# A change to a kernel

A Trainium2 kernel in raw Bass. Each change is traced through the code before it is run; then its result is given, and at the end why.

## The inputs

From the reference program:

~~~python
D_MODEL = 1024
BATCH = 1
SEQ = 256
DEPTH = 2
GRID_W = 64
HEAD_DIM = 64
NA_HEADS = (D_MODEL // 2) // HEAD_DIM
GQA_Q_HEADS = (D_MODEL // 2) // HEAD_DIM
GQA_KV_HEADS = GQA_Q_HEADS // 4
NA_KH_MAX = 8
NA_KW = 16
ROPE_THETA = 10000.0
Q_BLOCK = 128
NA_WIDTH = NA_HEADS * HEAD_DIM
GQA_WIDTH = GQA_Q_HEADS * HEAD_DIM
KV_WIDTH = GQA_KV_HEADS * HEAD_DIM
MIX_WIDTH = NA_WIDTH + GQA_WIDTH
IN_SPLITS = [NA_WIDTH, NA_WIDTH, NA_WIDTH, GQA_WIDTH, KV_WIDTH, KV_WIDTH]
IN_WIDTH = sum(IN_SPLITS)
IN_SPLIT_POINTS = [int(p) for p in np.cumsum(IN_SPLITS)[:-1]]
MEM_LEN = 256
MEM_HEADS = 4
MEM_HEAD_DIM = 128
MEM_WIDTH = MEM_HEADS * MEM_HEAD_DIM
D_FF = ((8 * D_MODEL // 3 + 127) // 128) * 128
CONV_W = 3
EPS = 1e-6
NEG_INF = -1e30
SSD_HEADS = 16
SSD_HEAD_DIM = 64
SSD_WIDTH = SSD_HEADS * SSD_HEAD_DIM
SSD_GROUPS = 4
SSD_STATE = 128
CONV_K = 4
SSD_CHUNK = 128
CONV_DIM = SSD_WIDTH + 2 * SSD_GROUPS * SSD_STATE
ATT_HEADS = 16
ATT_HEAD_DIM = 64
BAND_BLOCK = 128
def setup_inputs(seed=0):
    out = dict(first_inputs(seed))
    for name, value in second_inputs(seed + 1).items():
        if name != "x":
            out[name + "_2"] = value
    return out
def setup_inputs(seed=0):
    import zlib
    import numpy as np
    out = dict(_drawn_inputs(seed))
    spreads = {}
    factors = {'norm_mix': 4.271,
     'gqa_q_norm': 8.0,
     'gqa_k_norm': 8.0,
     'norm_mem_q': 8.0,
     'norm_mem_kv': 7.56,
     'ffn1_norm_2': 4.058,
     'd_skip_2': 37.256,
     'ssd_norm_2': 12.816,
     'q_norm_2': 22.08,
     'k_norm_2': 77.141,
     'ffn2_norm_2': 5.913,
     'conv_b_2': 3.253,
     'dt_bias_2': 2.711,
     'a_log_2': 3.3}
    for name, (base, spread) in spreads.items():
        noise = np.random.default_rng([zlib.crc32(name.encode()), seed]).standard_normal(out[name].shape)
        drawn = base * np.exp(spread * noise) if base else spread * noise
        out[name] = __import__('jax').numpy.asarray(drawn.astype(out[name].dtype))
    for name, factor in factors.items():
        out[name] = (out[name] * factor).astype(out[name].dtype)
    return out
~~~

## The kernel

This version passes the check below. Parts that the changes do not touch are left out, as marked.

~~~python
from contextlib import ExitStack
import numpy as np
import concourse.bass as bass
from concourse import mybir
F32 = mybir.dt.float32
FR = mybir.dt.float32r
I32 = mybir.dt.int32
ALU = mybir.AluOpType
ACT = mybir.ActivationFunctionType
AX = mybir.AxisListType
DEPTH = 2
S = 256
KD = 8
FF = 22
EPS = 1e-6
RAWS = 5
HS = 4
AHEAD = 3
# ... lines 19 to 33 left out
        self.sem, self.n, self.at = None, 0, {}
# ... lines 35 to 37 left out
    def then_inc(self, sig, *keys):
        sig.n += sig.step
        for k in keys:
            sig.at[k] = sig.n
        if self.ins is not None:
            self.ins.then_inc(sig.sem, sig.step)
class Queue:
    def __init__(self, eng=None):
        self.eng, self.reached = eng, {}
        self.half = 0
    def wait_ge(self, sig, key=None):
        if self.eng is None:
            return
        v = sig.n if key is None else sig.at[key]
        if v > self.reached.get(sig.name, 0):
            self.reached[sig.name] = v
            self.eng.wait_ge(sig.sem, v)
    def dma(self, dst, src):
        return Issued(self.eng and self.eng.dma_start(dst, src))
    def mm(self, o, l, r, first, last, share=False):
        return Issued(self.eng and self.eng.matmul(o, l, r, start=first, stop=last, skip_group_check=share))
    def turn(self, o, i, ident):
        return Issued(self.eng and self.eng.transpose(o, i, ident))
    def act(self, f, o, i, scale=1.0, bias=0.0, acc=None):
        if self.eng is None:
            return Issued(None)
        if f is ACT.Copy:
            return Issued(self.eng.activation(o, i, f, scale=scale))
        if acc is None:
            return Issued(self.eng.activation(o, i, f, bias=bias, scale=scale))
        return Issued(self.eng.activation(o, i, f, bias=bias, scale=scale, accum_out=acc))
    def tt(self, o, a, b, op):
        return Issued(self.eng and self.eng.tensor_tensor(o, a, b, op))
    def ts(self, o, a, s1, s2, o0, o1=None):
        if self.eng is None:
            return Issued(None)
        if o1 is None:
            return Issued(self.eng.tensor_scalar(o, a, s1, None, o0))
        return Issued(self.eng.tensor_scalar(o, a, s1, s2, o0, o1))
    def stt(self, o, a, s, b, o0, o1):
        return Issued(self.eng and self.eng.scalar_tensor_tensor(out=o, in0=a, scalar=s, in1=b, op0=o0, op1=o1))
# ... lines 79 to 88 left out
class Steps:
# ... lines 90 to 96 left out
    def rest(self):
        for _ in self.gen:
            pass
def build(nc, x, mem, wts, wdt, bias, par, cst, gf, out):
    with ExitStack() as ctx:
# ... lines 102 to 111 stand in the diff
        TMP = sb("TMP", [128, 5144])
        SQ = sb("SQ", [128, 4, 256])
        SS = sb("SS", [128, 16])
        M = sb("M", [128, 12288])
        CST = sb("CST", [128, C_N])
        PAR = sb("PAR", [128, P_N])
        RB = sb("RB", [128, S])
# ... lines 119 to 126 left out
        def signal(name, step=1):
            signals.append(Signal(name, step))
            return signals[-1]
# ... lines 130 to 135 left out
        tile, summed, spread, scored, turned, weighed, ssd = (
            signal(n) for n in ("tile", "summed", "spread", "scored", "turned", "weighed", "ssd"))
        hi, ahi, squared, aout, exped, ready = (
            signal(n) for n in ("hi", "ahi", "squared", "aout", "exped", "ready"))
# ... lines 140 to 145 stand in the diff
        SIDES = [(HH, HL, 0), (GH, GL, 14)]
        WHOLE = tuple(range(7))
        WT, SCB, TRB, OB, STB = (0, 1, 2), (3, 4), (5,), (6,), (7,)
# ... lines 149 to 151 left out
            return CST[:, C_GAIN + a:C_GAIN + a + 1] if a < P_CW else PAR[:, a:a + 1]
        def smc(a, n):
            return SM[:, a:a + n]
# ... lines 155 to 160 stand in the diff
        def Lw(side, k):
            _, l, o = SIDES[side]
            return l[:, o + k, :]
        def G(side, m):
            if side and m >= 14:
                return HH[:, m - 14, :], HL[:, m - 14, :]
            return GH[:, m, :], GL[:, m, :]
        def G2(side, m):
            if side and m >= 14:
                a, b = HH[:, m - 14:m - 12, :], HL[:, m - 14:m - 12, :]
            else:
                a, b = GH[:, m:m + 2, :], GL[:, m:m + 2, :]
            return a.rearrange("p k s -> p (k s)"), b.rearrange("p k s -> p (k s)")
        def src_t(i):
            return TMP[:, i % 2 * 512:i % 2 * 512 + 512]
        def exp_t(a, i):
            if a[0] == "dil":
                return TMP[:, 1024 + i % 4 * 384:1408 + i % 4 * 384]
            if i % 4 == 3:
                return M[:, 11776:12288]
            return TMP[:, 1024 + i % 4 * 512:1536 + i % 4 * 512]
# ... lines 182 to 204 left out
        def sq_wide(t):
            return TMP[:, t * 512:t * 512 + 512]
        def y_sq(m):
            return sq_t(m)
        def junk(i):
# ... lines 210 to 218 stand in the diff
            o = (3120 if st[0] == "wffn" else 2048) + t * 512
            return TMP[:, o:o + 512]
        NA_RATES = [3, 3, 3] + [1, 1, 0] * 3 + [1, 1, 1]
# ... lines 222 to 224 left out
        DIL_RATES = [1, 1, 1] + [1, 1, 0] * 3 + [0, 1, 0] * 5
        PREP_RATES = [0, 0, 0] + [0, 1, 0] + [1, 1, 0] + [0, 0, 0] + [1, 0, 0] * 5
        DIL_PARTS = [0, 0, 0] + [2, 2, 1] + [1, 1, 0] * 2 + [0, 1, 0] * 5
# ... lines 228 to 235 stand in the diff
        def taps_at(n):
# ... lines 237 to 242 stand in the diff
        R1, FG = smc(486, 4), smc(1004, 8)
        SCQ = SM[:, 540:560].rearrange("p (t n) -> p t n", t=2)
        SCN, SCM = smc(560, 2), smc(562, 2)
        SCL = SM[:, 580:644].rearrange("p (t n) -> p t n", t=2)
# ... lines 247 to 253 left out
        DT, EA, ADT = smc(852, 32), smc(884, 16), smc(900, 32)
# ... lines 255 to 274 left out
        def na_heads(L):
            hs = []
# ... lines 277 to 284 left out
        def gqa_heads(L):
            hs = []
            for h in range(8):
                g, m = h % 2, h // 2
                p0 = 64 * g
                hs.append(dict(q=[GQ[p0:p0 + 64, m, t * 128:t * 128 + 128] for t in range(2)],
                               k=[GK[p0:p0 + 64, :]] * 2,
                               scale=[SCQ[:, t, 2 * m + g:2 * m + g + 1] for t in range(2)], bias=None,
# ... lines 293 to 296 left out
        def mem_heads(L):
            hs = []
            for h in range(4):
                hs.append(dict(q=[MQ[:, h, t * 128:t * 128 + 128] for t in range(2)], k=[MK[:, h, :]] * 2,
                               scale=[SCM[:, t:t + 1] for t in range(2)], bias=None,
# ... lines 302 to 305 left out
        def dil_heads(L):
            hs = []
            for h in range(16):
                p0, m = 64 * (h % 2), h // 2
                hs.append(dict(q=[Q2[p0:p0 + 64, m, t * 128:t * 128 + 128] for t in range(2)],
                               k=[K2[p0:p0 + 64, m, 0:128], K2[p0:p0 + 64, m, :]],
                               scale=[SCL[:, t, 2 * place(m) + h % 2:2 * place(m) + h % 2 + 1] for t in range(2)],
# ... lines 313 to 321 left out
        def pe_program(e):
            holds, order, at = {}, list(range(8)), [0]
            def take(key, allowed):
                b = next(x for x in order if x in allowed)
# ... lines 326 to 332 stand in the diff
                return PS[b]
            def low_of(key):
                return glo if key[0] == "g" else alo
            def turn_x(st, c, by, allowed=WHOLE):
                for k in (4 * c, 4 * c + 2):
                    ps = take(("xt", st, k // 2), allowed)
                    for i in range(4):
                        t, f = i % 2, k + i // 2
                        e.wait_ge(*by(c, t))
                        src = X[:, t, f * 128:f * 128 + 128]
                        m = e.turn(ps[:, i * 128:i * 128 + 128], src, ident)
                    m.then_inc(turned, ("xt", st, k // 2))
            def turn_even(st, c, allowed=WHOLE):
                for k in (4 * c, 4 * c + 2):
                    ps = take(("xt", st, k // 2), allowed)
                    for i in range(4):
                        t, f = i % 2, k % 4 + i // 2
                        e.wait_ge(ready if st[0] == "wffn" else made, (st, c, t))
                        m = e.turn(ps[:, i * 128:i * 128 + 128], even_t(st, c, t)[:, f * 128:f * 128 + 128], ident)
                    m.then_inc(turned, ("xt", st, k // 2))
            def tm_wide(key, acts, ncol, allowed=WHOLE):
                ps = [take((key, t), allowed)[:, 0:ncol] for t in range(2)]
                for i, (ah, al, made_by) in enumerate(acts):
                    h, o = at[0] // 8, at[0] % 8 * 128
                    e.wait_ge(lo, h)
                    e.wait_ge(low_of(made_by), made_by)
                    wh, wl = WH[:, h % HS, o:o + ncol], WL[:, h % HS, o:o + ncol]
                    last = i == len(acts) - 1
                    at[0] += ncol // 128
                    for t in range(2):
# ... lines 363 to 365 left out
                        done = [(key, t)] if last else []
# ... lines 367 to 372 left out
            def fm_four(keys, acts, st, by, allowed=WHOLE):
                ps = [take(k, allowed)[:, 0:S] for k in keys]
                HALF[keys[0], 0] = at[0] // 8
                for part in range(2):
                    for n in range(4):
                        if part == 0 and n == (3 if st and st[0] in ("mq", "ffn") else 2) and st is not None:
                            turn_x(st, 1, by)
                        for i in range(4 * part, 4 * part + 4):
                            ah, al, made_by = acts[i]
                            h, o = at[0] // 8, at[0] % 8 * 128
                            e.wait_ge(lo, "first" if at[0] < 4 else h)
                            e.wait_ge(low_of(made_by), made_by)
# ... lines 385 to 389 left out
                            done = [keys[n]] if i == 7 else []
                            if at[0] % 8 == 0:
                                done.append(("half", h))
                            if done:
                                m.then_inc(tile, *done)
                        HALF[keys[n]] = h
            def fm_tile(key, acts, allowed=WHOLE):
                ps = take(key, allowed)[:, 0:S]
                for i, (ah, al, made_by) in enumerate(acts):
                    h, o = at[0] // 8, at[0] % 8 * 128
                    e.wait_ge(lo, h)
                    e.wait_ge(low_of(made_by), made_by)
                    wh, wl = WH[:, h % HS, o:o + 128], WL[:, h % HS, o:o + 128]
                    last = i == len(acts) - 1
# ... lines 404 to 407 left out
                    done = [key] if last else []
                    if at[0] % 8 == 0:
                        done.append(("half", h))
# ... lines 411 to 416 stand in the diff
                ps = take(key, allowed)
                for t in range(2):
                    m = e.mm(ps[:, t * 128:t * 128 + 128], cols[t], ident, True, True)
                m.then_inc(spread, key)
            def rms_over(st, allowed=WHOLE):
                e.wait_ge(small, ("rx", st))
                put_over(("rb", st), [RX[:, t:t + 1].to_broadcast([128, 128]) for t in range(2)], allowed)
            def residual(name, acts, st=None, allowed=WHOLE, late=None, first=None):
                for c in range(2):
                    for i, _ in enumerate(tm_wide((name, c), acts, 512, allowed if c or first is None else first)):
                        if c == 1 and st is not None and i == turn_at(len(acts)):
                            turn_x(st, 0, lambda c, t: (xnew, (name, c, t)), allowed)
                        if c == 0 and late is not None and i in late:
                            late[i]()
                        yield
            def run(gen):
                for _ in gen:
                    pass
# ... lines 435 to 493 left out
            def block1(L):
# ... lines 495 to 554 left out
                def onward():
                    acts = [(GH[:, m, :], GL[:, m, :], (("na", L), m)) for m in range(4)]
                    yield from residual(("wo1", L), acts, allowed=WT + STB)
                    acts = [(GH[:, m, :], GL[:, m, :], (("gqa", L), m)) for m in range(4, 8)]
# ... lines 559 to 566 left out
                def values():
                    yield from tm_wide(("mv", L), mkv, 512, WT)
                    acts = [(GH[:, m, :], GL[:, m, :], (("mem", L), m)) for m in range(2)]
# ... lines 570 to 573 left out
                acts = [(GH[:, m, :], GL[:, m, :], (("mem", L), m)) for m in range(2, 4)]
# ... lines 575 to 583 left out
                fm_tile(("up", L, 5), ffn, (BANK["up", L, 1],))
                for n in range(6, 2 * FF):
                    fm_tile(("up", L, n), whole)
# ... lines 587 to 611 stand in the diff
                    swiglu("f1", 0, side, lambda c, t: (xnew, (("down", 1), c, t)), ("mix2", 0))
                else:
                    swiglu("f1", 1, side, lambda c, t: (xnew, (("f2", 0, "down"), c, t)), ("mix2", 1))
                mix, whole = acts_of(("mix2", L), side), acts_of(("wmix2", L), 1 - side)
                def turn_qk(b, q, allowed):
                    ps = take(("qkt", L, b, q), allowed)
                    if b in (1, 2):
                        e.wait_ge(scaled, ("k2", L, b, q))
                    else:
                        e.wait_ge(aout, ("qk", L, b))
# ... lines 622 to 624 left out
                    m.then_inc(turned, ("qkt", L, b, q))
# ... lines 626 to 635 left out
                def dt_turn():
                    ps = take(("dtt", L), (6, 7))
                    e.wait_ge(aout, ("dt", L))
# ... lines 639 to 677 left out
                def others():
# ... lines 679 to 682 left out
                    acts = [(GH[:, m, :], GL[:, m, :], (("dil", L), m)) for m in range(8)]
# ... lines 684 to 775 left out
        def act_program(e):
            norms = []
            def highs(key):
                highs_to(min(HALF[key] + AHEAD, 2 * UNITS - 1))
            def highs_to(n):
                while e.half <= n:
                    h = e.half
                    e.wait_ge(raw[h % RAWS], h)
                    if h >= HS:
                        e.wait_ge(tile, ("half", h - HS))
                    e.act(ACT.Copy, WH[:, h % HS, :], RAW[:, h % RAWS, :]).then_inc(hi, h)
                    e.half += 1
            def high_x(st, k, gain, side):
                e.wait_ge(turned, ("xt", st, k // 2))
                e.act(ACT.Copy, H(side, k), bank(("xt", st, k // 2))[:, k % 2 * 256:k % 2 * 256 + 256],
                      scale=gain).then_inc(ahi, (st, k))
# ... lines 792 to 803 left out
            def gained_squares(c):
                for t in range(2):
                    e.wait_ge(made, ("gx", c, t))
                    e.wait_ge(squared)
                    e.act(ACT.Square, junk(t), gate_t(t), acc=SS[:, 4 + 2 * t + c:5 + 2 * t + c]).then_inc(
                        squared, ("gx", c, t))
# ... lines 810 to 829 left out
            def run(gen):
                for _ in gen:
                    pass
# ... lines 833 to 871 left out
                def high(i):
                    e.wait_ge(weighed, (a, i))
                    if two:
                        d = heads[2 * i]["dst"]
                        e.act(ACT.Copy, GH[:, d, :], bank((a, "o", i))[:, 0:256]).then_inc(ahi, (a, d))
                        return
                    for j in (2 * i, 2 * i + 1):
                        d = heads[j]["dst"]
                        e.act(ACT.Copy, GH[:, d, :], bank((a, "o", j))[:, 0:256]).then_inc(ahi, (a, d))
# ... lines 881 to 906 left out
            def block1(L):
# ... lines 908 to 1050 left out
                def identity(n):
# ... lines 1052 to 1060 left out
                    else:
                        e.wait_ge(tile, key)
                        e.act(ACT.Identity, conv_c(n), bank(key)[:, 0:S], scale=w, bias=col(pb + P_CB + ch)).then_inc(
                            ready, ("id", L, n))
                def gate(p):
                    e.wait_ge(made, ("c", L, 2 * p))
                    c = conv_c(2 * p)
                    e.act(ACT.Silu, c, c).then_inc(ready, ("silu", L, 2 * p))
                def high(p):
                    e.wait_ge(made, ("gv", L, p))
                    e.act(ACT.Copy, G(1, p)[0], conv_c(2 * p + 1)).then_inc(ahi, ("g", L, p))
                highs(("up", L, 0))
                e.wait_ge(small, ("rx", ("ffn", L)))
                for c in range(2):
                    for t in range(2):
                        e.act(ACT.Copy, even_t(("wffn", L), c, t), X[:, t, c * 512:c * 512 + 512],
                              scale=RX[:, t:t + 1]).then_inc(ready, (("wffn", L), c, t))
# ... lines 1078 to 1089 left out
                if L + 1 < DEPTH:
                    run(residual(("down", L), FF, ("mix", L + 1), lambda k: col(pb + P1 + P_MIX + k), 1))
                else:
                    run(residual(("down", L), FF, ("f1", 0), lambda k: FG[:, k:k + 1], 1, gained=True))
# ... lines 1094 to 1128 stand in the diff
                def gain1(k):
                    return FG[:, k:k + 1] if L == 0 else col(pb + Q_F1 + k)
                def gain2(k):
# ... lines 1132 to 1135 left out
                e.act(ACT.Copy, WDH[:, :], WD[:, :]).then_inc(ready, ("wdh", L))
                def raw_out(b):
                    for t in range(2):
# ... lines 1139 to 1144 left out
                        if t == 0:
                            i.then_inc(aout, key)
                        else:
                            i.then_inc(aout, key, ("qk", L, b))
                def features(b, q):
                    key = ("qkt", L, b, q)
                    e.wait_ge(turned, key)
                    m = (0, 0, 4, 4)[b] + 2 * q
                    dst = (K2 if b in (1, 2) else Q2)[:, m:m + 2, :].rearrange("p m s -> p (m s)")
                    e.act(ACT.Copy, dst, bank(key)[:, :], scale=col(pb + (Q_KN if b in (1, 2) else Q_QN))).then_inc(
                        aout, key)
                def band(m):
                    key = ("xbc", L, m)
                    e.wait_ge(tile, key)
                    e.act(ACT.Identity, band_t(m), bank(key)[:, 0:S], scale=col(pb + Q_CW + m + 48),
                          bias=col(pb + Q_CB + m)).then_inc(ready, ("band", L, m))
                def silu(m):
# ... lines 1162 to 1282 left out
        def dve_program(e):
            def lows(key):
                lows_to(min(HALF[key] + AHEAD, 2 * UNITS - 1))
            def lows_to(n):
                while e.half <= n:
                    h = e.half
                    e.wait_ge(hi, h)
                    e.tt(WL[:, h % HS, :], RAW[:, h % RAWS, :],
                         WH[:, h % HS, :].bitcast(F32), ALU.subtract).then_inc(lo, h)
                    e.half += 1
# ... lines 1293 to 1345 left out
            def rms_over(st):
                e.wait_ge(spread, ("rb", st))
                e.copy(RB[:, :], bank(("rb", st))[:, 0:S]).then_inc(dout, ("rb", st))
# ... lines 1349 to 1357 left out
            def final_norm(st):
                e.wait_ge(squared, ("gx", 1, 1))
                mean_square(0)
                y = newton(2)
                e.copy(R1[:, 0:2], y).then_inc(small, "r1")
                e.tt(smc(2, 2), y, y, ALU.mult).then_inc(small)
                e.tt(R1[:, 2:4], SS[:, 4:7:2], SS[:, 5:8:2], ALU.add).then_inc(small)
                e.wait_ge(small)
                e.stt(smc(2, 2), smc(2, 2), 1.0 / 1024, R1[:, 2:4], ALU.mult, ALU.mult).then_inc(small)
                e.wait_ge(small)
                e.ts(smc(0, 2), smc(2, 2), EPS, None, ALU.add).then_inc(small)
            def final_norm_end(st):
                y = newton(2)
                e.tt(RX, y, R1[:, 0:2], ALU.mult).then_inc(small, ("rx", st))
            def settle(c, t):
                xs = X[:, t, c * 512:c * 512 + 512]
                e.stt(xs, xs, R1[:, t:t + 1], GF[:, c * 512:c * 512 + 512], ALU.mult, ALU.mult).then_inc(
                    xnew, ("settle", c, t))
# ... lines 1376 to 1407 left out
            def run(gen):
                for _ in gen:
                    pass
            def attention(a, heads, widths, fill, rates, two=True, prep=None):
                n, tot, rate = len(heads) // 2, sum(widths), iter(rates)
                def low(i):
                    for j in ((2 * i + 1,) if two else (2 * i, 2 * i + 1)):
                        d, o = heads[j]["dst"], (a, "o", i if two else j)
                        e.wait_ge(ahi, (a, d))
                        e.tt(GL[:, d, :], bank(o)[:, 0:256], GH[:, d, :].bitcast(F32), ALU.subtract).then_inc(
                            alo, (a, d), o)
# ... lines 1419 to 1471 left out
            def block1(L):
                side = 1 if L else 0
                pb = L * P1
                def gain(k):
                    return col(pb + P_MIX + k)
# ... lines 1477 to 1630 left out
                def taps(n):
# ... lines 1632 to 1635 left out
                    if n < 6:
# ... lines 1637 to 1639 left out
                        e.stt(c, u[:, 2:258], col(w + 88), c, ALU.mult, ALU.add).then_inc(made, ("c", L, n))
                    else:
                        ps = bank(key)
                        e.stt(c[:, 1:S], ps[:, 0:S - 1], col(w), c[:, 1:S], ALU.mult, ALU.add).then_inc(made)
                        e.wait_ge(made)
                        e.stt(c[:, 0:S - 1], ps[:, 1:S], col(w + 88), c[:, 0:S - 1], ALU.mult, ALU.add).then_inc(
                            made, ("c", L, n), key)
                def product(p):
                    c = conv_t(2 * p + 1)[:, 260:516]
                    e.wait_ge(ready, ("silu", L, 2 * p))
                    e.wait_ge(made, ("c", L, 2 * p + 1))
                    e.tt(c, conv_t(2 * p)[:, 260:516], c, ALU.mult).then_inc(made, ("gv", L, p))
                def scaled_tile(n):
                    key = ("up", L, n)
                    e.wait_ge(tile, key)
                    e.tt(conv_t(n)[:, 1:257], bank(key)[:, 0:S], RB[:, :], ALU.mult).then_inc(dout, key)
                e.wait_ge(edged, L)
                for n in range(2 * FF + 5):
# ... lines 1658 to 1669 left out
                    for p in pair_at(n, 1, 1):
                        product(p)
                if L + 1 < DEPTH:
                    run(residual(("down", L), FF, ("mix", L + 1), lambda k: col(pb + P1 + P_MIX + k), 1))
# ... lines 1674 to 1697 stand in the diff
                    gained_x(1)
# ... lines 1699 to 1722 stand in the diff
                def gain1(k):
                    return FG[:, k:k + 1] if L == 0 else col(pb + Q_F1 + k)
                def gain2(k):
# ... lines 1726 to 1735 left out
                e.wait_ge(ready, ("wdh", L))
                e.tt(WDL[:, :], WD[:, :], WDH[:, :].bitcast(F32), ALU.subtract).then_inc(made, ("wdl", L))
                def dt_in_tokens():
# ... lines 1739 to 1744 left out
                    m.then_inc(dout, ("dtt", L))
                    e.wait_ge(dout)
                    e.stt(AB_, X_, -1.0, X_, ALU.mult, ALU.max).then_inc(small, ("ab", L))
                def dt_ratio():
                    e.wait_ge(ready, ("u", L))
                    e.ts(Z_, U_, 2.0, None, ALU.add).then_inc(small)
# ... lines 1751 to 1753 left out
                    e.tt(Z_, U_, Z_, ALU.mult).then_inc(small)
                    e.wait_ge(small)
                    e.tt(Z2_, Z_, Z_, ALU.mult).then_inc(small)
# ... lines 1757 to 1965 left out
            def last_scales(L):
# ... lines 1967 to 1969 left out
                for t in range(2):
                    e.ts(v3[:, t, :], SUMS[:, t, 24:32], RX2[:, t:t + 1], EPS, ALU.mult, ALU.add).then_inc(small)
                y3 = newton(16).rearrange("p (t n) -> p t n", t=2)
                for t in range(2):
                    e.ts(SCL[:, t, 24:32], y3[:, t, :], RX[:, t:t + 1], 0.125, ALU.mult, ALU.mult).then_inc(
# ... lines 1975 to 1980 left out
            e.tt(FG, PAR[:, P_FINAL:P_FINAL + 8], PAR[:, DEPTH * P1 + Q_F1:DEPTH * P1 + Q_F1 + 8], ALU.mult).then_inc(
# ... lines 1982 to 1985 left out
        def pool_program(e):
            def tables(L):
# ... lines 1988 to 1990 left out
                for b, (c, sn) in enumerate(((QC, QS), (KC, KS))):
                    g = cc(C_GR + 128 * L + 64 * b, 64)
                    e.tt(c, cos, g.unsqueeze(1).to_broadcast([128, 2, 64]), ALU.mult)
                    for h in range(2):
                        gh = g.rearrange("p (a r f) -> p a r f", a=2, r=2)[:, :, 1 - h, :]
                        m = e.tt(halves(sn, h), halves(sin, h), gh.unsqueeze(1).to_broadcast([128, 2, 2, 16]), ALU.mult)
                m.then_inc(tabled, L)
            def divide(a, n, widths):
                for j in range(n):
                    den = smc(522 + 4 * (j % 4), 2)
# ... lines 2001 to 2007 stand in the diff
                    e.wait_ge(cst_in, 0)
                else:
                    e.wait_ge(made, ("gk", L - 1))
# ... lines 2011 to 2017 left out
                m.then_inc(edged, L)
                for p in range(FF):
# ... lines 2020 to 2026 stand in the diff
                    for q in range(2):
                        for t in range(2):
                            k = raw_t(b, t)[:, q * 256:q * 256 + 256].rearrange("p (h d) -> p h d", h=4)
                            o = 8 * b + 4 * q
                            by = SCL[:, t, o:o + 4].unsqueeze(2).to_broadcast([128, 4, 64])
                            m = e.tt(k, k, by, ALU.mult)
                        m.then_inc(scaled, ("k2", L, b, q))
                divide(("dil", L), 16, [128, 256])
                for m in range(8):
                    y = XC[:, m, :]
# ... lines 2037 to 2042 stand in the diff
                    e.wait_ge(lo, h - RAWS)
                e.dma(RAW[:, h % RAWS, :], wts[h // 2, :, h % 2 * 1024:h % 2 * 1024 + 1024]).then_inc(raw[h % RAWS], h)
            e.dma(X[:, :, 0:512], x[:, :, 0:512]).then_inc(x_in[0], 0)
# ... lines 2046 to 2072 left out
            for c in range(2):
                for t in range(2):
                    e.wait_ge(xnew, (("f2", DEPTH - 1, "down"), c, t))
# ... lines 2076 to 2086 left out
        def _(e):
            sp_program(Queue(e))
        @block.scalar
        def _(e):
            act_program(Queue(e))
        @block.vector
        def _(e):
            dve_program(Queue(e))
        @block.tensor
        def _(e):
            pe_program(Queue(e))
        @block.gpsimd
        def _(e):
            pool_program(Queue(e))
def by_feature(w):
    k, n = w.shape
    return w.reshape(k // 128, 128, n // 128, 128).transpose(1, 2, 0, 3).reshape(128, -1)
def four_tiles(w):
    return w.reshape(2, 4, 128, 4, 128).transpose(2, 0, 3, 1, 4).reshape(128, -1)
# ... lines 2106 to 2117 stand in the diff
        w = d["w_in"][l]
        gq = w[:, 1536:2048].reshape(1024, 2, 4, 64).transpose(0, 2, 1, 3).reshape(1024, 512)
        hs += [four_tiles(w[:, 0:512]), by_feature(w[:, 512:768]), by_token(w[:, 1024:1536], 512),
# ... lines 2121 to 2125 left out
        hs += [by_token(wo[0:512], 512), by_token(go, 512), four_tiles(d["w_mem_q"][l]), by_token(kv[:, 512:1024], 512),
               by_token(d["w_mem_o"][l][0:256], 512), by_token(d["w_mem_o"][l][256:512], 512)]
        up = d["w_up"][l].reshape(1024, 2, FF, 128).transpose(0, 2, 1, 3).reshape(1024, -1)
# ... lines 2129 to 2135 stand in the diff
            hs += [by_feature(w[:, 1024 + 128 * n:1152 + 128 * n]), wide[:, 512 * n:512 * n + 512]]
# ... lines 2137 to 2143 stand in the diff
    return v.reshape(-1, 128).T
def parameters(d):
    c = []
# ... lines 2147 to 2173 left out
def constants():
# ... lines 2175 to 2181 left out
    for dim in range(64):
        ax, half, f = dim // 32, (dim % 32) // 16, dim % 16
# ... lines 2184 to 2228 left out
~~~

## The check

Each version is built for the chip and then run in the instruction-level simulator with its race detector on. The run must end, and the outputs must be finite and agree with the reference within bounds. A version can fail by a data race, a semaphore race, a deadlock, NaN or inf, wrong values, a read of memory that it has not written, or a refusal by the build. The simulator fills memory that was never written with NaN and refuses most reads of bytes that still belong to an earlier tile.

## Change 1, to the kernel above

~~~diff
--- before.py
+++ after.py
@@ -102,10 +102,10 @@
         def sb(name, shape, dt=F32):
             return ctx.enter_context(nc.sbuf_tensor(name, shape, dt))
         X = sb("X", [128, 2, 1024])
-        HH = sb("HH", [128, KD, S], FR)
-        HL = sb("HL", [128, KD, S], FR)
-        GH = sb("GH", [128, FF, S], FR)
-        GL = sb("GL", [128, FF, S], FR)
+        HX = sb("HX", [128, 2, KD, S], FR)
+        HH, HL = HX[:, 0, :, :], HX[:, 1, :, :]
+        GX = sb("GX", [128, 2, FF, S], FR)
+        GH, GL = GX[:, 0, :, :], GX[:, 1, :, :]
         RAW = sb("RAW", [128, RAWS, 1024])
         WH = sb("WH", [128, HS, 1024], FR)
         WL = sb("WL", [128, HS, 1024], FR)
@@ -140,6 +140,7 @@
         lo, alo, xnew, dout, small, added, made = (
             signal(n) for n in ("lo", "alo", "xnew", "dout", "small", "added", "made"))
         tabled, scaled = signal("tabled"), signal("scaled")
+        joined, gscaled = signal("joined"), signal("gscaled")
         edged, glo = signal("edged"), signal("glo")
         gated = signal("gated")
         BANK, HALF = {}, {}
@@ -155,6 +156,8 @@
         ident = cc(C_ID, 128)
         def bank(key):
             return PS[BANK[key]]
+        def halves_of(side):
+            return HX if side == 0 else GX[:, :, 14:22, :]
         def H(side, k):
             h, _, o = SIDES[side]
             return h[:, o + k, :]
@@ -210,9 +213,9 @@
             return TMP[:, 3072 + i % 2 * 512:3584 + i % 2 * 512]
         def gate_t(t):
             return TMP[:, t * 512:t * 512 + 512]
-        def hid_t(b, t):
-            o = 2048 + (b % 2 * 2 + t) * 512
-            return TMP[:, o:o + 512]
+        def pair_t(n):
+            o = (1024, 1536, 2048, 2560, 4096, 4608)[n // 2 % 6] + n % 2 * 256
+            return TMP[:, o:o + 256]
         def even_t(st, c, t):
             if st[0] == "wffn" and c == 1:
                 return SQ.rearrange("p k s -> p (k s)")[:, t * 512:t * 512 + 512]
@@ -228,8 +231,6 @@
         def place(j):
             return j if j < 4 else j + 8 if j < 8 else j - 4
         SSD_RATE = 1.5
-        def hidden_at(b):
-            return 6 if b == 5 else 3
         def turn_at(n):
             return 0 if n <= 2 else 1 if n <= 4 else 2
         TAPPED = [6, 6, 7, 7, 8, 9, 9, 10, 11, 11, 12, 12, 13, 14] + [d + 1 for d in range(14, 2 * FF)]
@@ -237,6 +238,9 @@
             return [d for d in range(2 * FF) if TAPPED[d] == n]
         def pair_at(n, u, lag):
             return [p for p in range(FF) if TAPPED[2 * p + u] == n - lag]
+        LAG = 8
+        def pair_in(n, lag):
+            return [(n - lag) // 2] if (n - lag) % 2 == 0 and 0 <= (n - lag) // 2 < FF else []
         GF = M[:, 0:1024]
         MEMT = TMP[:, 0:2048].rearrange("p (t d) -> p t d", t=2)
         RX, RX2, RM = smc(480, 2), smc(482, 2), smc(484, 2)
@@ -326,7 +330,7 @@
                 order.remove(b)
                 order.append(b)
                 old = holds.get(b)
-                for by in (aout, dout, alo, xnew, made):
+                for by in (aout, dout, alo, xnew, made, joined):
                     if old in by.at:
                         e.wait_ge(by, old)
                 holds[b], BANK[key] = key, b
@@ -411,6 +415,41 @@
                     if done:
                         m.then_inc(tile, *done)
                 HALF[key] = h
+            def step_halves(ps, both, ah, made_by, first, last):
+                h, o = at[0] // 8, at[0] % 8 * 128
+                e.wait_ge(lo, h)
+                e.wait_ge(low_of(made_by), made_by)
+                e.mm(ps[:, :], WH[:, h % HS, o:o + 128], both, first, False)
+                m = e.mm(ps[:, 0:S], WL[:, h % HS, o:o + 128], ah, False, last)
+                at[0] += 1
+                return h, m
+            def fm_halves(key, acts, xs, allowed=WHOLE):
+                ps = take(key, allowed)
+                for i, (ah, _, made_by) in enumerate(acts):
+                    last = i == len(acts) - 1
+                    h, m = step_halves(ps, xs[:, :, i, :], ah, made_by, i == 0, last)
+                    done = [key] if last else []
+                    if at[0] % 8 == 0:
+                        done.append(("half", h))
+                    if done:
+                        m.then_inc(tile, *done)
+                HALF[key] = h
+            def fm_four_halves(keys, acts, xs, st, by):
+                ps = [take(k, WHOLE) for k in keys]
+                HALF[keys[0], 0] = at[0] // 8
+                for part in range(2):
+                    for n in range(4):
+                        if part == 0 and n == 2:
+                            turn_x(st, 1, by)
+                        for i in range(4 * part, 4 * part + 4):
+                            ah, _, made_by = acts[i]
+                            h, m = step_halves(ps[n], xs[:, :, i, :], ah, made_by, i == 0, i == 7)
+                            done = [keys[n]] if i == 7 else []
+                            if at[0] % 8 == 0:
+                                done.append(("half", h))
+                            if done:
+                                m.then_inc(tile, *done)
+                        HALF[keys[n]] = h
             def acts_of(st, side):
                 return [(H(side, k), Lw(side, k), (st, k)) for k in range(KD)]
             def put_over(key, cols, allowed=WHOLE):
@@ -587,25 +626,15 @@
                 acts = [(*G(1, m), ("g", L, m)) for m in range(FF)]
                 run(residual(("down", L), acts, ("mix", 1) if L == 0 else ("f1", 0)))
             def swiglu(f, L, side, by, st=None):
-                acts = acts_of((f, L), side)
-                def turn_hidden(b):
-                    for m in range(4 * b, min(4 * b + 4, FF), 2):
-                        ps = take((f, L, "ht", m // 2), WHOLE)
-                        for i in range(4):
-                            t, c = i % 2, m % 4 + i // 2
-                            e.wait_ge(dout, ((f, L, "u", b), t))
-                            x = e.turn(ps[:, i * 128:i * 128 + 128], hid_t(b, t)[:, c * 128:c * 128 + 128], ident)
-                        x.then_inc(turned, (f, L, "ht", m // 2))
-                for b in range(6):
-                    ncol = 512 if b < 5 else 256
-                    for i, _ in enumerate(tm_wide((f, L, "g", b), acts, ncol)):
-                        if b == 0 and i == 1:
-                            turn_x((f, L), 1, by)
-                        if b >= 1 and i == hidden_at(b):
-                            turn_hidden(b - 1)
-                    run(tm_wide((f, L, "u", b), acts, ncol))
+                acts, xs = acts_of((f, L), side), halves_of(side)
+                fm_four_halves([(f, L, "t", n) for n in range(4)], acts, xs, (f, L), by)
+                spread_at = 5 if f == "f1" and L == 0 else 4
+                for n in range(4, 2 * FF):
+                    if n == spread_at:
+                        rms_over((f, L))
+                    fm_halves((f, L, "t", n), acts, xs)
                 acts = [(*G(side, m), (f, L, "g", m)) for m in range(FF)]
-                run(residual((f, L, "down"), acts, st, late={8: lambda: turn_hidden(5)}))
+                run(residual((f, L, "down"), acts, st))
             def block2(L):
                 side = 0 if L else 1
                 if L == 0:
@@ -1094,35 +1123,35 @@
             def conv_c(n):
                 return conv_t(n)[:, 260:516]
             def swiglu(f, L, side, gain, then=(), final=False):
-                def hidden(b):
-                    for m in range(4 * b, min(4 * b + 4, FF), 2):
-                        e.wait_ge(turned, (f, L, "ht", m // 2))
-                        e.act(ACT.Copy, G2(side, m)[0], bank((f, L, "ht", m // 2))[:, :]).then_inc(
-                            ahi, (f, L, "g", m), (f, L, "g", m + 1))
-                for b in range(6):
-                    ncol = 512 if b < 5 else 256
-                    for i in range(KD):
-                        highs(((f, L, "g", b), i))
-                        if b == 0 and i == 1:
-                            for k in range(4, 8):
-                                high_x((f, L), k, gain(k), side)
-                            if final:
-                                gained_squares(1)
-                        if b >= 1 and i == hidden_at(b):
-                            hidden(b - 1)
-                    for i in range(KD):
-                        highs(((f, L, "u", b), i))
-                        if i == 0:
-                            if b == 0:
-                                e.wait_ge(small, ("rx", (f, L)))
-                            for t in range(2):
-                                key = ((f, L, "g", b), t)
-                                e.wait_ge(tile, key)
-                                if b >= 1:
-                                    e.wait_ge(dout, ((f, L, "u", b - 1), t))
-                                e.act(ACT.Silu, gate_t(t)[:, 0:ncol], bank(key)[:, 0:ncol],
-                                      scale=RX[:, t:t + 1]).then_inc(aout, key)
-                run(residual((f, L, "down"), FF, *then, late={9: lambda: hidden(5)}))
+                def rest(n):
+                    key = (f, L, "t", n)
+                    e.wait_ge(tile, key)
+                    if n >= 12:
+                        e.wait_ge(alo, (f, L, "g", n // 2 - 6))
+                    e.act(ACT.Copy, pair_t(n), bank(key)[:, S:2 * S]).then_inc(aout, key)
+                def gate(p):
+                    e.wait_ge(gscaled, (f, L, "gate", p))
+                    e.act(ACT.Silu, pair_t(2 * p), pair_t(2 * p)).then_inc(ready, (f, L, "silu", p))
+                def high(p):
+                    e.wait_ge(made, (f, L, "h", p))
+                    e.act(ACT.Copy, G(side, p)[0], pair_t(2 * p + 1)).then_inc(ahi, (f, L, "g", p))
+                highs_to(HALF[(f, L, "t", 0), 0] + AHEAD)
+                for k in range(4, 8):
+                    high_x((f, L), k, gain(k), side)
+                if final:
+                    gained_squares(1)
+                for n in range(2 * FF + LAG):
+                    if n < 2 * FF:
+                        highs((f, L, "t", n))
+                    else:
+                        highs((((f, L, "down"), 0), n - 2 * FF))
+                    for p in pair_in(n, 6):
+                        high(p)
+                    for p in pair_in(n, 3):
+                        gate(p)
+                    if n < 2 * FF:
+                        rest(n)
+                run(residual((f, L, "down"), FF, *then))
             def block2(L):
                 side = 0 if L else 1
                 pb = DEPTH * P1 + L * P2
@@ -1674,24 +1703,19 @@
                 else:
                     run(residual(("down", L), FF, ("f1", 0), lambda k: FG[:, k:k + 1], 1, gained=True))
             def swiglu(f, L, side, gain, then=(), final=False):
-                def hidden(b):
-                    for m in range(4 * b, min(4 * b + 4, FF), 2):
-                        gh, gl = G2(side, m)
-                        e.wait_ge(ahi, (f, L, "g", m))
-                        e.tt(gl, bank((f, L, "ht", m // 2))[:, :], gh.bitcast(F32), ALU.subtract).then_inc(
-                            alo, (f, L, "g", m), (f, L, "g", m + 1), (f, L, "ht", m // 2))
-                def product(b):
-                    ncol = 512 if b < 5 else 256
-                    for t in range(2):
-                        key = ((f, L, "u", b), t)
-                        e.wait_ge(tile, key)
-                        e.wait_ge(aout, ((f, L, "g", b), t))
-                        if b >= 2:
-                            e.wait_ge(turned, (f, L, "ht", 2 * b - 3))
-                        e.stt(hid_t(b, t)[:, 0:ncol], bank(key)[:, 0:ncol], RX[:, t:t + 1], gate_t(t)[:, 0:ncol],
-                              ALU.mult, ALU.mult).then_inc(dout, key)
-                for k in range(2):
-                    lows(((f, L, "g", 0), k))
+                def join(n):
+                    key, u = (f, L, "t", n), pair_t(n)
+                    e.wait_ge(aout, key)
+                    e.tt(u, u, bank(key)[:, 0:S], ALU.add).then_inc(joined, key)
+                def product(p):
+                    e.wait_ge(gscaled, (f, L, "silu", p))
+                    e.wait_ge(joined, (f, L, "t", 2 * p + 1))
+                    e.tt(pair_t(2 * p + 1), pair_t(2 * p + 1), pair_t(2 * p), ALU.mult).then_inc(made, (f, L, "h", p))
+                def low(p):
+                    gh, gl = G(side, p)
+                    e.wait_ge(ahi, (f, L, "g", p))
+                    e.tt(gl, pair_t(2 * p + 1), gh.bitcast(F32), ALU.subtract).then_inc(alo, (f, L, "g", p))
+                lows_to(HALF[(f, L, "t", 0), 0] + AHEAD)
                 for k in range(4, 8):
                     low_x((f, L), k, gain(k), side)
                 if final:
@@ -1699,24 +1723,27 @@
                 else:
                     norm((f, L))
                     e.wait_ge(small)
-                for b in range(6):
-                    for i in range(KD):
-                        lows(((f, L, "g", b), i))
-                        if final and b == 0 and i == 4:
-                            final_norm((f, L))
-                        if final and b == 0 and i == 6:
-                            final_norm_end((f, L))
-                            e.wait_ge(small)
-                        if b >= 1 and i == 0:
-                            product(b - 1)
-                        if b >= 1 and i == hidden_at(b):
-                            hidden(b - 1)
-                    for i in range(KD):
-                        lows(((f, L, "u", b), i))
-                        if final and b == 1 and i % 2 == 1:
-                            settle(i // 4, i // 2 % 2)
-                run(residual((f, L, "down"), FF, *then, scaled=True,
-                             late={0: lambda: product(5), 9: lambda: hidden(5)}))
+                for n in range(2 * FF + LAG):
+                    if 1 <= n <= 2 * FF:
+                        join(n - 1)
+                    if final and n == 0:
+                        final_norm((f, L))
+                    if final and n == 1:
+                        final_norm_end((f, L))
+                        e.wait_ge(small)
+                    if n < 2 * FF:
+                        lows((f, L, "t", n))
+                    else:
+                        lows((((f, L, "down"), 0), n - 2 * FF))
+                    if n == 3:
+                        rms_over((f, L))
+                    if final and 10 <= n < 14:
+                        settle((n - 10) // 2, n % 2)
+                    for p in pair_in(n, 7):
+                        low(p)
+                    for p in pair_in(n, 5):
+                        product(p)
+                run(residual((f, L, "down"), FF, *then, scaled=True))
             def block2(L):
                 side = 0 if L else 1
                 pb = DEPTH * P1 + L * P2
@@ -2001,7 +2028,7 @@
                     e.wait_ge(small, (a, "den", j))
                     for t in range(2):
                         sl = keys_of(widths, t)
-                        m = e.ts(exp_t(a, j)[:, sl], exp_t(a, j)[:, sl], den[:, t:t + 1], None, ALU.mult)
+                        m = e.ts(exp_t(a, j)[:, sl], exp_t(a, j)[:, sl], den[:, t:t + 1], 1.0, ALU.mult, ALU.mult)
                     m.then_inc(scaled, (a, "p", j))
             for L in range(DEPTH):
                 if L == 0:
@@ -2020,7 +2047,19 @@
                     gh, gl = G(1, p)
                     e.wait_ge(ahi, ("g", L, p))
                     e.tt(gl, conv_t(2 * p + 1)[:, 260:516], gh.bitcast(F32), ALU.subtract).then_inc(glo, ("g", L, p))
+            def swiglu(f, L):
+                e.wait_ge(dout, ("rb", (f, L)))
+                for p in range(FF + 1):
+                    if p < FF:
+                        a = pair_t(2 * p)
+                        e.wait_ge(joined, (f, L, "t", 2 * p))
+                        e.tt(a, a, RB[:, :], ALU.mult).then_inc(gscaled, (f, L, "gate", p))
+                    if p >= 1:
+                        a = pair_t(2 * p - 2)
+                        e.wait_ge(ready, (f, L, "silu", p - 1))
+                        e.tt(a, a, RB[:, :], ALU.mult).then_inc(gscaled, (f, L, "silu", p - 1))
             for L in range(DEPTH):
+                swiglu("f1", L)
                 e.wait_ge(small, ("scl", L, 0))
                 for b in (1, 2):
                     e.wait_ge(aout, ("qk", L, b))
@@ -2037,6 +2076,7 @@
                     e.wait_ge(dout, ("z", L, m))
                     e.wait_ge(dout, ("y", L, m))
                     e.tt(y, y, Z[:, m, :], ALU.mult).then_inc(gated, ("yz", L, m))
+                swiglu("f2", L)
         def sp_program(e):
             def half(h):
                 if h >= RAWS:
@@ -2106,12 +2146,9 @@
 def by_token(w, ncol):
     k, n = w.shape
     return w.reshape(k // 128, 128, n // ncol, ncol).transpose(1, 2, 0, 3).reshape(128, -1)
-def hidden_blocks(a, b):
-    out = []
-    for o in range(0, a.shape[1], 512):
-        n = min(512, a.shape[1] - o)
-        out += [by_token(a[:, o:o + n], n), by_token(b[:, o:o + n], n)]
-    return out
+def hidden_pairs(a, b):
+    w = np.stack([a.reshape(1024, FF, 128), b.reshape(1024, FF, 128)], 2).reshape(1024, -1)
+    return [four_tiles(w[:, 0:512]), by_feature(w[:, 512:])]
 def weights(d):
     hs = []
     for l in range(DEPTH):
@@ -2129,7 +2166,7 @@
         hs += [four_tiles(up[:, 0:512]), by_feature(up[:, 512:]), by_token(d["w_down"][l], 512)]
     for l in range(DEPTH):
         w = d["w_in_2"][l]
-        hs += hidden_blocks(d["ffn1_w_gate_2"][l], d["ffn1_w_up_2"][l]) + [by_token(d["ffn1_w_down_2"][l], 512)]
+        hs += hidden_pairs(d["ffn1_w_gate_2"][l], d["ffn1_w_up_2"][l]) + [by_token(d["ffn1_w_down_2"][l], 512)]
         hs += [by_token(w[:, 3088:3600], 512), by_token(w[:, 4112:4624], 512)]
         wide = np.concatenate([by_token(w[:, 4624:5136], 512), by_token(w[:, 3600:4112], 512)], 1)
         for n in range(16):
@@ -2137,7 +2174,7 @@
         hs += [by_token(w[:, 5136:6160], 512), by_feature(w[:, 0:1024])]
         wo = d["w_out_2"][l]
         hs += [by_token(wo[1024:2048], 512), by_token(wo[0:1024], 512)]
-        hs += hidden_blocks(d["ffn2_w_gate_2"][l], d["ffn2_w_up_2"][l]) + [by_token(d["ffn2_w_down_2"][l], 512)]
+        hs += hidden_pairs(d["ffn2_w_gate_2"][l], d["ffn2_w_up_2"][l]) + [by_token(d["ffn2_w_down_2"][l], 512)]
     h = np.concatenate(hs, 1)
     return np.ascontiguousarray(h.reshape(128, UNITS, 2048).transpose(1, 0, 2))
 def feature_cols(v):
~~~

### Trace

1. Hunks in order.
- HH/HL become slices of HX [128,2,8,256], and GH/GL slices of GX [128,2,22,256].
- Semaphores joined and gscaled are added, with `halves_of`.
- `hid_t` gives way to `pair_t`, TMP in six 512-column slots.
- `hidden_at` goes; LAG and `pair_in` arrive.
- `take` also waits on joined.
- PE gets `step_halves`, `fm_halves`, `fm_four_halves`; swiglu is rewritten on PE, ACT and DVE, with a new Pool swiglu.
- `divide` gets a second scalar 1.0.
- Weight packing becomes `hidden_pairs`.

2. Space and aliasing. HX is 2·8·256 columns, the sum of HH and HL; GX equals GH plus GL. Growth is zero. Side 1 inputs are `GX[:, :, 14:22, :]`, matching `SIDES` offset 14. Hidden output G(1,p) goes to GH 0..13, then HH 0..7, disjoint from those inputs. Side 0 reads HX and writes GH 0..21, also disjoint.

3. Weights. `four_tiles` orders [p, part, n, i, c], which is the loop nest of `fm_four_halves`; `by_feature` orders n, then k. The stack puts gate p at tile 2p and up p at 2p+1. The count is 44·8 = 352 tiles, 44 halves; the old packing had 22·2·8 = 352 too. SP's half numbering and the start of down hold.

4. Matmul. `e.mm(ps[:, :], WH[...], both, first, False)` streams 2×256 = 512 columns into one 2 KiB bank; the second adds WL·xh into columns 0:256. Does the start clear something it should not? The Trainium skill's PSUM page says first_mm clears the whole bank's bits. Only i=0's first matmul carries it, and it writes all 512 columns, so every later one accumulates. Columns 0:256 hold WH·xh+WL·xh, and 256:512 hold WH·xl; their sum is the three-term product. The stop flag sits only on the half-width matmul, and the moving operand is 3-D against a 2-D output. Builder treatment of both is unseen; the skill gives last_mm no hardware effect. The moving size is at the 512 limit.

5. The wait on inputs: `low_of(made_by)` with key ((f,L),k) gives alo. DVE's low_x follows ACT's high, so both HX halves exist.

6. PSUM evacuation. ACT `rest(n)` waits tile, reads columns 256:512, increments aout. DVE `join` waits aout, reads 0:256, increments joined. Can ACT and DVE meet in a bank? The aout wait orders them. `take` waits on aout and joined for the old key, so reuse follows both. The join's PSUM input is only one; the other is SBUF.

7. `pair_t` slots: bases 1024, 1536, 2048, 2560, 4096, 4608; the last column is 5120, within 5144. junk occupies 3072:4096 and gate_t 0:1024, so gained squares do not overlap. Reuse: rest(12) writes slot 0 after `alo (f,L,"g",0)`. low(0) waited ahi from high(0), which waited made from product(0), which waited gscaled silu 0. Thus the last ACT, DVE and Pool accesses to both halves precede. rest(43) waits low(15), pair 15 being slot 3, as pair 21 is. Before the first trip, rest(0) waits a tile that lies behind the previous residual on PE; block1's Pool lows reach PE through glo. Some other TMP users are in omitted lines.

8. Chain for a pair: rest(2p), join(2p), Pool gate (times RB), ACT Silu, Pool times RB, product with join(2p+1), high, low. Each link has a named wait: aout, joined, gscaled, ready, gscaled, made, ahi. Value: silu(g·r)·r·u, equal to the old silu(g·r)·(u·r). After the fold to feature-major, RB[:, s]=RX of token s, from `put_over` with the broadcast RX against the identity, so the scale lies along the free axis as needed.

9. Does the start deadlock? PE part 0 uses acts 0..3; turn_x runs before n=2; acts 4..7 wait for alo. ACT issues highs for halves 0..3 first (needing the half before base, already finished), then high_x. DVE does lows 0..3, then low_x. Good.
At n=3 ACT `gate(0)` waits Pool, which waits `("rb",(f,L))`, which DVE copies at n=3 after join(2), which needs spread. For f1, L=0 PE issues spread after tile 4. Tile 4 needs half 4: HALF[t0]=2 relative, so highs at n=0 reach half 5, and lows likewise. Its bank: t0..t3, two xt, then t4 is the seventh of seven; rb then takes t0's bank, released by join(0) at DVE n=1. RX comes from final_norm_end at n=1, before rms_over at 3. With spread at 4, rb takes the seventh and t4 t0's bank. No cycle.

10. Middle trip, ACT n=20: highs(t20) reach half 23 and wait half 19. high(7) waits product(7) at DVE n=19, which needs join(18) (ACT rest at 18), lows to half 22 (highs at 19), and Pool silu 7. Pool silu 7 follows gate 8, which waits joined 16, at DVE n=17. ACT gate(7) ran at n=17. rest(20) waits low(4) at DVE n=15. All point backwards.

11. End: join(43) at DVE 44, gate(21) at ACT 45, product(21) at 47, high(21) at 48, low(21) at 49; the loop runs to 51. Meanwhile highs for down i=7 reach half 50 and wait half 46, down acts 4 and 5, whose lows were at n=15 and 17. No cycle. Pool silu 21 runs at p=22 of FF+1 trips.

12. RB reuse: Pool reads RB until silu 21; DVE waits that gscaled in product(21) before any later RB write. Pool's first read waits dout. Pool touches SBUF only, as required.

13. settle at n=10..13 covers (0,0),(0,1),(1,0),(1,1). PE's reads of X precede through turned, ahi and low_x. R1 is covered by the small wait at n=1. The `divide` change multiplies by 1.0: same value, legal op pair.

14. Removed waits: those on turned "ht" go with their transposes; residual calls lose only `late`. Semaphores joined and gscaled each have one incrementing engine, DVE and Pool, so counts are in order.

15. Weighing: no order, count or value failed. The riskiest new access is rest(n) overwriting a slot that three engines use; `e.wait_ge(alo, (f, L, "g", n // 2 - 6))` closes it. What remains is the builder's view of the 3-D moving operand and the partial-width stop, and omitted TMP users. The forecast is a pass.

Verdict before the run: it passes the check (chance of passing: 77 in 100).

### Result

The version passed the check. It also gave the right result on a Trainium2 chip.

## Why change 1 passed

A near version deadlocked:

~~~text
DeadlockException: Deadlock detected!
simulate(): machine quiescent with 22 timeline(s) still parked — deadlock:
  core 0 I-15697: parked on SemWait { wait: SyncWait { sync_type: semaphore, id: 125, ant_name: Some("s_aout"), wait_mode: sem_ge_imm, wait_value: Some(114), wait_reg: None }, receive_overhead_ns: 12 }
  core 0 I-23745: parked on SemWait { wait: SyncWait { sync_type: semaphore, id: 131, ant_name: Some("s_dout"), wait_mode: sem_ge_imm, wait_value: Some(49), wait_reg: None }, receive_overhead_ns: 8 }
[cut]
~~~

From that version to this one:

~~~diff
--- before.py
+++ after.py
@@ -629,5 +629,5 @@
                 acts, xs = acts_of((f, L), side), halves_of(side)
                 fm_four_halves([(f, L, "t", n) for n in range(4)], acts, xs, (f, L), by)
-                spread_at = 7 if f == "f1" and L == 0 else 5
+                spread_at = 5 if f == "f1" and L == 0 else 4
                 for n in range(4, 2 * FF):
                     if n == spread_at:
@@ -1724,18 +1724,17 @@
                     norm((f, L))
                     e.wait_ge(small)
-                spread_at = 5 if final else 3
                 for n in range(2 * FF + LAG):
                     if 1 <= n <= 2 * FF:
                         join(n - 1)
+                    if final and n == 0:
+                        final_norm((f, L))
+                    if final and n == 1:
+                        final_norm_end((f, L))
+                        e.wait_ge(small)
                     if n < 2 * FF:
                         lows((f, L, "t", n))
                     else:
                         lows((((f, L, "down"), 0), n - 2 * FF))
-                    if final and n == 1:
-                        final_norm((f, L))
-                    if final and n == 2:
-                        final_norm_end((f, L))
-                        e.wait_ge(small)
-                    if n == spread_at:
+                    if n == 3:
                         rms_over((f, L))
                     if final and 10 <= n < 14:
~~~

The easiest place to break is the first use of `RB`. On ACT, trip n = 3 runs `gate(0)` before `rest(3)`. `gate(0)` waits for Pool's `gscaled`, and Pool first waits `e.wait_ge(dout, ("rb", (f, L)))`, which only DVE's `rms_over` raises.

DVE's `join(n - 1)` waits for ACT's `rest(n - 1)`. So DVE must copy `RB` before it needs `rest(3)`, that is, before `join(3)` at n = 4. `if n == 3:` does this: the last join before it is `join(2)`, served by `rest(2)` at ACT's n = 2. `final_norm` at n = 0 and `final_norm_end` at n = 1 give `RX` in time for the spread.

The near version had `spread_at = 5 if final else 3`. With `final`, DVE stops in `join(3)`, ACT in `gate(0)`, Pool on the missing copy: a cycle. The parked wait on `s_aout` for 114 is likely for ACT's `rest(3)`, and the one on `s_dout` for 49 likely Pool's; the message names no engine or line. The deciding rule comes from the code: each engine's program order plus these waits.

The trace in hindsight. Step 9 decided it: it followed `gate(0)` through Pool and `rb` to DVE's copy "at n=3 after join(2)". It did not say that `rest(3)` stands behind `gate(0)`, so it did not show that n = 3 is the last safe trip.

The recounts hold: half 5 at n = 0, half 23 with half 19 at n = 20, `low(15)` before `rest(43)`, half 50 with half 46 at the end.

The result settles the doubts of step 4, the 3-D moving operand and the half-width stop, and the chip's right result covers them too. Step 7's omitted TMP users rested on left-out lines.

To carry over. When one engine's loop waits for a scale that another engine copies inside its own loop, find the first trip that uses the scale, and check that the copying engine needs nothing before the copy which the waiting engine issues after that wait.
